# A change to a kernel

A Trainium2 kernel in raw Bass. Each change is traced through the code before it is run; then its result is given, and at the end why.

## The inputs

From the reference program:

~~~python
D_MODEL = 1024
BATCH = 1
SEQ = 256
DEPTH = 2
DEC_BATCH = 8
DEC_SEQ = 1
PAST_LEN = 2048
PAGE_SIZE = 128
POOL_WIDTH = D_MODEL // 2
LRU_WIDTH = D_MODEL - POOL_WIDTH
MIX_WIDTH = POOL_WIDTH + LRU_WIDTH
IN_WIDTH = POOL_WIDTH + 2 * LRU_WIDTH
POOL_WINDOWS = (2, 4, 8, 16)
N_POOL_GROUPS = len(POOL_WINDOWS)
POOL_GROUP_DIM = POOL_WIDTH // N_POOL_GROUPS
POOL_BUF = max(POOL_WINDOWS) - 1
N_LRU_HEADS = 8
LRU_HEAD_DIM = LRU_WIDTH // N_LRU_HEADS
CONV_WIDTH = 4
LRU_C = 8.0
D_FF = 128 * int(round(8 * D_MODEL / 3 / 128))
N_MOD = 9
ALPHA = (2 * DEPTH) ** 0.25
BETA = (8 * DEPTH) ** -0.25
LN_EPS = 1e-5
kernel_name = "hybrid_pool_rglru_macaron_deepnorm_step"
_drawn_inputs = setup_inputs
def setup_inputs(seed: int = 0) -> dict:
    key = jax.random.key(seed)
    ks = jax.random.split(key, 32)
    f32 = jnp.float32
    n = lambda k, s, sc: jax.random.normal(k, s, f32) * sc
    u = jax.random.uniform(ks[20], (DEPTH, LRU_WIDTH), f32, 0.9, 0.999)
    s = u ** (1.0 / LRU_C)
    lam = jnp.log(s) - jnp.log1p(-s)
    return {
        "x_prompt": n(ks[0], (BATCH, SEQ, D_MODEL), 1.0),
        "x_sample": n(ks[1], (DEC_BATCH, DEC_SEQ, D_MODEL), 1.0),
        "state_pool": n(ks[2], (DEPTH, DEC_BATCH, POOL_BUF, POOL_WIDTH), 1.0),
        "state_conv": n(ks[3], (DEPTH, DEC_BATCH, CONV_WIDTH - 1, LRU_WIDTH), 1.0),
        "state_rglru": n(ks[4], (DEPTH, DEC_BATCH, LRU_WIDTH), 0.5),
        "c_prompt": n(ks[5], (BATCH, D_MODEL), 1.0),
        "c_sample": n(ks[6], (DEC_BATCH, D_MODEL), 1.0),
        "w_ada": n(ks[7], (DEPTH, D_MODEL, N_MOD * D_MODEL), 0.1 * D_MODEL ** -0.5),
        "b_ada": n(ks[8], (DEPTH, N_MOD * D_MODEL), 0.01),
        "ffn1_wgu": n(ks[9], (DEPTH, D_MODEL, 2 * D_FF), D_MODEL ** -0.5),
        "ffn1_wdown": n(ks[10], (DEPTH, D_FF, D_MODEL), BETA * D_FF ** -0.5),
        "w_in": n(ks[11], (DEPTH, D_MODEL, IN_WIDTH), D_MODEL ** -0.5),
        "w_out": n(ks[12], (DEPTH, MIX_WIDTH, D_MODEL), BETA * MIX_WIDTH ** -0.5),
        "w_pool": n(ks[13], (DEPTH, N_POOL_GROUPS, POOL_GROUP_DIM, POOL_GROUP_DIM), POOL_GROUP_DIM ** -0.5),
        "pool_scale": 1.0 + n(ks[14], (DEPTH, POOL_WIDTH), 0.1),
        "conv_w": n(ks[15], (DEPTH, CONV_WIDTH, LRU_WIDTH), CONV_WIDTH ** -0.5),
        "conv_b": n(ks[16], (DEPTH, LRU_WIDTH), 0.01),
        "w_rg_a": n(ks[17], (DEPTH, N_LRU_HEADS, LRU_HEAD_DIM, LRU_HEAD_DIM), LRU_HEAD_DIM ** -0.5),
        "b_rg_a": n(ks[18], (DEPTH, LRU_WIDTH), 0.01),
        "w_rg_x": n(ks[19], (DEPTH, N_LRU_HEADS, LRU_HEAD_DIM, LRU_HEAD_DIM), LRU_HEAD_DIM ** -0.5),
        "b_rg_x": n(ks[21], (DEPTH, LRU_WIDTH), 0.01),
        "lru_lambda": lam,
        "ffn2_wgu": n(ks[22], (DEPTH, D_MODEL, 2 * D_FF), D_MODEL ** -0.5),
        "ffn2_wdown": n(ks[23], (DEPTH, D_FF, D_MODEL), BETA * D_FF ** -0.5),
        "ln_g": 1.0 + n(ks[24], (DEPTH, 3, D_MODEL), 0.02),
        "ln_b": n(ks[25], (DEPTH, 3, D_MODEL), 0.02),
    }
def setup_inputs(seed=0):
    import zlib
    import numpy as np
    out = dict(_drawn_inputs(seed))
    spreads = {}
    factors = {'b_rg_a': 26.194, 'b_rg_x': 8.0}
    for name, (base, spread) in spreads.items():
        noise = np.random.default_rng([zlib.crc32(name.encode()), seed]).standard_normal(out[name].shape)
        drawn = base * np.exp(spread * noise) if base else spread * noise
        out[name] = __import__('jax').numpy.asarray(drawn.astype(out[name].dtype))
    for name, factor in factors.items():
        out[name] = (out[name] * factor).astype(out[name].dtype)
    return out
~~~

## The kernel

This version passes the check below. Parts that the changes do not touch are left out, as marked.

~~~python
from contextlib import ExitStack
import concourse.bass as bass
from concourse import mybir
from concourse.alu_op_type import AluOpType as ALU
ACT = mybir.ActivationFunctionType
F32 = mybir.dt.float32
F32R = mybir.dt.float32r
AX_X = mybir.AxisListType.X
P = 128
SLOTS = 3
ADA_SLOTS = 4
WINDOWS = (2, 4, 8, 16)
class Own:
    def __init__(self, eng, sem):
        self.eng, self.sem, self.n = eng, sem, 0
    def did(self, ins):
        ins.then_inc(self.sem, 1)
        self.n += 1
    def wait(self):
        self.eng.wait_ge(self.sem, self.n)
# ... lines 21 to 23 left out
def trunk(nc: bass.Bass, x_prompt, x_sample, state_pool, state_conv, state_rglru, c_prompt, c_sample,
# ... lines 25 to 27 left out
    DEPTH, D, _ = w_in.shape
    TP = x_prompt.shape[1]
    B = x_sample.shape[0]
    T = TP + B
    DT = D // P
    FT = ffn1_wdown.shape[1] // P
    WT = pool_scale.shape[1] // P
    BUF = state_pool.shape[2]
    CW = conv_w.shape[1]
    NMOD = w_ada.shape[2] // D
    HD = w_rg_a.shape[2]
    C = 1 + B
# ... lines 40 to 43 left out
    UP_UNITS, DOWN_UNITS, IN_UNITS, OUT_UNITS = FT, 12, 6, 6
    UNITS = 2 * (UP_UNITS + DOWN_UNITS) + IN_UNITS + OUT_UNITS
    UP = (0, UP_UNITS + DOWN_UNITS + IN_UNITS + OUT_UNITS)
    DOWN = (UP[0] + UP_UNITS, UP[1] + UP_UNITS)
    IN = DOWN[0] + DOWN_UNITS
    OUT = IN + IN_UNITS
    ALL_UNITS = DEPTH * UNITS
# ... lines 51 to 57 left out
        return 16 * P
    S1, SC1, G1, S2, SC2, G2, S3, SC3, G3 = range(NMOD)
# ... lines 60 to 82 stand in the diff
    with ExitStack() as ctx:
        def sb(name, shape, dt=F32, c=ctx):
            return c.enter_context(nc.sbuf_tensor(name, shape, dt))
        def sem(name):
            return ctx.enter_context(nc.semaphore(name))
# ... lines 88 to 90 left out
        ada_raw = sb("ada_raw", [P, ADA_SLOTS, DT // 2, D // 2])
        x = sb("x", [P, DT, T])
        z = sb("z", [P, DT, T])
        with ExitStack() as c0:
            m_hi = sb("m_hi", [P, DT, T], F32R, c0)
        sqs = sb("sqs", [P, DT, T])
        m_lo = sb("m_lo", [P, DT, T], F32R)
# ... lines 98 to 112 left out
            sq = sb("sq", [P, DT, T], c=c3)
# ... lines 114 to 130 left out
        part = sb("part", [P, HALVES, P])
        coef = sb("coef", [P, 2, DT, C])
        spare = sb("spare", [P, 1])
        mod = sb("mod", [P, NMOD, DT, C])
        cT = sb("cT", [P, DT, 32])
# ... lines 136 to 141 stand in the diff
        s_rows = sb("s_rows", [P, WT * P])
        pT = sb("pT", [P, DEPTH, NMOD * DT + 6 * DT])
        qT = sb("qT", [P, DEPTH, 9 * WT])
# ... lines 145 to 150 left out
        wp = sb("wp", [P, WT, P])
        wg = sb("wg", [P, 2, WT, P])
        bank = [ctx.enter_context(nc.psum_tensor(f"bank{i}", [P, 512], F32)) for i in range(8)]
        MEAN, VAR = 4, 5
        ROWS = 2
        GATES = ((0, 0, 4), (0, 1, 5), (1, 0, 0), (1, 1, 1), (0, 2, 2), (0, 3, 3), (1, 2, 0), (1, 3, 1))
        def bias_mod(l):
            return pT[:, l, 0:NMOD * DT].rearrange("p (v m) -> p v m", v=NMOD)
# ... lines 159 to 166 left out
        PSC, CB, BA, BX, LAM = 0, 5, 6, 7, 8
# ... lines 168 to 170 left out
        param_landed = [sem(f"param_landed{l}") for l in range(DEPTH)]
        w_landed = [sem(f"w_landed{i}") for i in range(SLOTS)]
        ada_landed = [sem(f"ada_landed{i}") for i in range(ADA_SLOTS)]
# ... lines 174 to 178 left out
        units_done = sem("units_done")
# ... lines 180 to 183 left out
        ada_used = sem("ada_used")
        hi_split = sem("hi_split")
        gate_done = sem("gate_done")
# ... lines 187 to 198 stand in the diff
        first_sum = sem("first_sum")
# ... lines 200 to 208 left out
        rstd_ready = sem("rstd_ready")
# ... lines 210 to 216 stand in the diff
        gates_read = sem("gates_read")
# ... lines 218 to 229 left out
        rows_ready = sem("rows_ready")
# ... lines 231 to 236 stand in the diff
        fin_copied = sem("fin_copied")
# ... lines 238 to 246 left out
        def ready(eng, g):
            eng.wait_ge(lo_split, g + 1)
        block = ctx.enter_context(nc.Block())
        @block.sync
        def _(sync):
            def load_unit(g):
                l, u, slot = g // UNITS, g % UNITS, g % SLOTS
                if g >= SLOTS:
                    ready(sync, g - SLOTS)
                if u < DOWN[0] or UP[1] <= u < DOWN[1]:
                    f = int(u >= UP[1])
                    half = raw[:, slot].rearrange("p (h k c) -> p h k c", h=2, c=P)
                    for h in range(2):
                        sync.dma_start(half[:, h], gu_view[f][l, h, u - UP[f]]).then_inc(w_landed[slot], 16)
                elif u < IN or u >= DOWN[1]:
                    f = int(u >= DOWN[1])
                    pair, third = divmod(u - DOWN[f], 3)
                    dst = raw[:, slot].rearrange("p (k c) -> p k c", c=2 * P)
                    for a, b in ((0, 4), (4, 7)):
                        sync.dma_start(dst[:, a:b], down_view[f][l, third, pair, :, a:b])\
                            .then_inc(w_landed[slot], 16)
                elif u < OUT:
                    dst = raw[:, slot].rearrange("p (k c) -> p k c", c=2 * P)
                    for k in (0, 4):
                        sync.dma_start(dst[:, k:k + 4], in_view[l, u - IN, :, k:k + 4]).then_inc(w_landed[slot], 16)
                else:
                    m, n, kh = OUT_PLAN[u - OUT]
                    dst = raw[:, slot, 0:4 * n * P].rearrange("p (k c) -> p k c", c=n * P)
                    for k in (0, 2):
                        sync.dma_start(dst[:, k:k + 2],
                                       out_view[l, :, 4 * kh + k:4 * kh + k + 2, m * P:(m + n) * P])\
# ... lines 278 to 291 stand in the diff
            y_view = y_prompt.rearrange("o (a p) d -> p (o a) d", p=P)
            sync.wait_ge(fin_read, 2)
            sync.dma_start(y_view[:, :, 0:D // 2], x_rows[:, :, 0:D // 2]).then_inc(y_stored, 16)
            sync.wait_ge(fin_copied, 2)
            sync.dma_start(y_view[:, :, D // 2:D], x_rows[:, :, D // 2:D]).then_inc(y_stored, 16)
# ... lines 297 to 300 left out
        def _(pool):
            pool.memset(ident[:], 0.0).then_inc(consts, 1)
            pool.memset(mean_w[:], 1.0 / D).then_inc(consts, 1)
            pool.memset(shift_w[:], 1.0 / (4 * P)).then_inc(consts, 1)
            pool.memset(cT[:], 0.0).then_inc(consts, 1)
            pool.memset(eps[:], EPS).then_inc(consts, 1)
            pool.memset(wg[:], 0.0).then_inc(consts, 1)
# ... lines 308 to 313 left out
            pool.affine_select(out=ident[:], in_=ident[:], compare_op=ALU.not_equal, fill=1.0, base=0,
# ... lines 315 to 330 stand in the diff
            def load_heads(l):
                load(l, wp[:], w_pool[l].rearrange("g c d -> c g d"))
                for k, a in enumerate((w_rg_a, w_rg_x)):
# ... lines 334 to 343 stand in the diff
            def finish_x(l, i):
# ... lines 345 to 347 left out
                for m in range(DT):
                    pool.wait_ge(less_mean, n * DT + m + 1)
                    pool.tensor_tensor(x[:, m], z[:, m], rstd[:], ALU.mult).then_inc(x_scaled, 1)
                    pool.wait_ge(x_scaled, n * DT + m + 1)
                    pool.tensor_scalar(x[:, m], x[:, m], ln_g_of(l, i)[:, m:m + 1], ln_b_of(l, i)[:, m:m + 1],
                                       ALU.mult, ALU.add).then_inc(x_ready, 1)
# ... lines 354 to 369 left out
            pool.wait_ge(stored, DEPTH * 2 * 16)
            pool.wait_ge(rows_stored, DEPTH * 6 * 16)
        N_CONSTS = 7 + WT + sum(w - 1 for w in WINDOWS)
        @block.tensor
        def _(pe):
            def transpose_rows(out, rows):
                return pe.transpose(out, rows, ident[0:rows.shape[0], 0:rows.shape[0]])
            pe.wait_ge(consts, N_CONSTS)
            pe.wait_ge(c_silu, 1)
            for m in range(DT):
                t = transpose_rows(bank[0][:, m * C:(m + 1) * C], c_rows[:, m * P:(m + 1) * P])
            t.then_inc(init_out, 1)
            pe.wait_ge(x_landed, 32)
# ... lines 383 to 393 stand in the diff
                mm = pe.matmul(out, lo, r_hi, start=False, stop=stop)
                if stop and done is not None:
                    mm.then_inc(done, 1)
                return mm
            def weight(slot, i):
                return w_hi[:, slot, i * P:(i + 1) * P], w_lo[:, slot, i * P:(i + 1) * P]
            def stat(out, w, src, start, stop):
# ... lines 401 to 411 stand in the diff
                        pe.wait_ge(ada_landed[c], (a + 1) * 16)
                    for g in range(4):
                        mm = pe.matmul(b[32 * g:32 * g + 32, 0:P], cT[:, k, :],
                                       ada_raw[:, c, k % 4, g * P:(g + 1) * P], start=k == 0, stop=k == DT - 1,
                                       tile_position=(0, 32 * g))
# ... lines 417 to 429 stand in the diff
            def beside(g):
                if g in FIRST_HALF:
                    ada_part(FIRST_HALF[g], 0)
# ... lines 433 to 436 left out
            def keep_warm(b, n):
                for _ in range(n):
                    pe.matmul(b[:, 0:P], ident[:], ident[:], start=True, stop=True)
            def prepare(l, b0, b1):
                for m in range(WT):
# ... lines 442 to 463 stand in the diff
                    if n >= 3:
                        pe.wait_ge(gate_read, turn - 2)
                    for k in range(DT):
                        product(bank[b][:, 0:T], *weight(g % SLOTS, k), m_hi[:, k], m_lo[:, k],
                                k == 0, k == DT - 1, gate_done)
                    if n >= 3:
                        pe.wait_ge(up_read, turn - 2)
# ... lines 471 to 480 stand in the diff
                h0_turn = (2 * l + f) * FT
# ... lines 482 to 532 left out
            def turn_rows(l):
                for i, (src, end) in enumerate(((up, BUF + T), (ul, CW - 1 + T), (hs, T))):
                    for m in range(WT):
                        mm = pe.matmul(bank[ROWS][32 * i:32 * i + 32, m * P:(m + 1) * P],
                                       src[:, m, end - 32:end], ident[:], start=True, stop=True,
                                       tile_position=(0, 32 * i))
                mm.then_inc(rows_out, 1)
            def mixer(l, vector):
                g0 = l * UNITS + IN
                ready(pe, g0)
                ready(pe, g0 + 1)
                for k in range(DT):
                    pe.wait_ge(m_ready, l * MODS + DT + k + 1)
                    for u in range(2):
                        for i in range(2):
                            mm = product(bank[2 * u + i][:, 0:T], *weight((g0 + u) % SLOTS, 2 * k + i),
                                         m_hi[:, k], m_lo[:, k], k == 0, k == DT - 1,
                                         units_done if i else None)
                ada_turns(vector)
                for u in range(2, IN_UNITS):
                    if u == 5:
                        pe.wait_ge(gates_read, l * 2 + 1)
                        pe.wait_ge(param_landed[l], N_PARAM * 16)
                        for i, (kind, m, b) in enumerate(GATES):
                            if i in (0, 4):
                                pe.wait_ge(xc_ready, l * 2 + i // 4 + 1)
                            if i >= 6:
# ... lines 560 to 566 left out
                    for i in range(2):
                        for k in range(DT):
                            mm = product(bank[2 * (u % 3) + i][:, 0:T], *weight((g0 + u) % SLOTS, 2 * k + i),
                                         m_hi[:, k], m_lo[:, k], k == 0, k == DT - 1)
                    mm.then_inc(units_done, 1)
# ... lines 572 to 576 left out
                gap = vector + 1
# ... lines 578 to 580 left out
                g0 = l * UNITS + OUT
                pe.wait_ge(ypool_done, l * WT + WT)
                pe.wait_ge(gates_read, l * 2 + 2)
                for i, (m0, w, kh) in enumerate(OUT_PLAN):
                    ready(pe, g0 + i)
# ... lines 586 to 592 stand in the diff
                        for k in range(4):
                            mm = product(bank[m0 + m][:, 0:T], *weight((g0 + i) % SLOTS, k * w + m),
                                         m_hi[:, 4 * kh + k], m_lo[:, 4 * kh + k],
                                         kh == 0 and k == 0, kh == 1 and k == 3)
# ... lines 597 to 613 stand in the diff
                vector = l * NMOD + (S3, SC3)[l]
                ada_part(vector, 0)
# ... lines 616 to 619 left out
                    keep_warm(bank[6], 12)
# ... lines 621 to 635 stand in the diff
                    c = (2 * (m % 2) + a) * P
                    t = pe.transpose(bank[m // 2][:, c:c + P], x[:, m, a * P:(a + 1) * P], ident[:])
# ... lines 638 to 640 left out
        def _(act):
            act.dma_start(c_rows[0:1, :], c_prompt).then_inc(c_landed, 16)
            act.dma_start(c_rows[1:C, :], c_sample).then_inc(c_landed, 16)
# ... lines 644 to 655 left out
            def ada_copy(a, h):
                act.wait_ge(ada_used, a * CHUNKS + 2 * h + 2)
                act.activation(part[:, h], bank[ADA_BANK[a][h]][:, 0:P], ACT.Copy).then_inc(part_ready, 1)
            def ada_copies(a):
                ada_copy(a, 0)
                ada_copy(a, 1)
# ... lines 662 to 666 left out
            def square(out, src, ready, count):
                act.wait_ge(ready, count)
                act.activation(out, src, ACT.Square).then_inc(squared, 1)
            def deviation(n):
                act.wait_ge(var_ready, n // 3 * 2 + n % 3 // 2 + 1)
                act.activation(rstd[:], rstd[:], ACT.Sqrt, bias=eps[:]).then_inc(std_ready, 1)
# ... lines 673 to 675 left out
            def high(l, i):
                n = 3 * l + i - 1
                first = (l * 3 + i) * DT
                for m in range(DT):
                    act.wait_ge(scaled, n * DT + m + 1)
# ... lines 681 to 704 stand in the diff
                    if n:
                        split(g + 2)
                    beside(g - 1)
                    act.wait_ge(gate_done, turn + 1)
                    act.activation(gate_act[:], bank[2 * (n % 3)][:, 0:T], ACT.Silu).then_inc(gate_read, 1)
                    act.wait_ge(up_read, turn + 1)
                    act.activation(h_hi[:, n], h_full[:], ACT.Copy).then_inc(h_hi_done, 1)
# ... lines 712 to 730 left out
            def mixer(l, vector):
# ... lines 732 to 779 left out
                act.activation(m_hi[:, WT:], z[:, WT:], ACT.Copy).then_inc(m_hi_done, 1)
# ... lines 781 to 788 left out
                act.activation(s_rows[0:96], bank[ROWS][0:96, :], ACT.Copy).then_inc(rows_ready, 1)
                if l:
# ... lines 791 to 803 stand in the diff
                down_phase(l, 0)
                split(l * UNITS + IN + 2)
# ... lines 806 to 816 left out
            for m in range(DT):
                act.wait_ge(scaled, 5 * DT + m + 1)
                act.activation(x[:, m], x[:, m], ACT.Identity, bias=ln_b_of(1, 2)[:, m:m + 1]).then_inc(final_x, 1)
# ... lines 820 to 825 left out
        def _(dve):
            own = Own(dve, vector_steps)
            dve.wait_ge(consts, N_CONSTS)
# ... lines 829 to 835 stand in the diff
                if g >= ALL_UNITS:
                    return
                n = width(g)
# ... lines 839 to 860 stand in the diff
                    finish_vector(FIRST_HALF[g - 2])
            def coefficients(l, i):
# ... lines 863 to 869 stand in the diff
                own.did(dve.tensor_tensor(coef[:, 1], coef[:, 1], mod[:, shift], ALU.add))
# ... lines 871 to 889 stand in the diff
            def residual(tiles, gate, base, done):
                own.wait()
# ... lines 892 to 895 left out
                own.wait()
                for m, b in tiles:
                    dve.tensor_tensor(z[:, m, TP:T], stmp[:, m], base[:, m, TP:T], ALU.add).then_inc(done, 1)
# ... lines 899 to 905 left out
            def normalise(l, i, late):
                n = l * 3 + i
                ln, lm = (l, i + 1) if i < 2 else (l + 1, 0)
                first = highs(ln, lm)
# ... lines 910 to 912 left out
                def full(m):
                    dve.scalar_tensor_tensor(sq[:, m, 0:TP], z[:, m, 0:TP], coef[:, 0, m, 0:1], rstd[:, 0:TP],
                                             ALU.mult, ALU.mult).then_inc(scaled, 1)
                def low(m):
                    dve.wait_ge(m_hi_done, first + (m + 2 if m else 1))
# ... lines 918 to 920 left out
                full(0)
                own.then(dve.tensor_tensor(samples, z[:, :, TP:T], rstd[:, TP:T].unsqueeze(1).broadcast_to([P, DT, B]),
# ... lines 923 to 929 stand in the diff
                   .then_inc(m_ready, 1)
                full(1)
                for m in range(2, DT):
# ... lines 933 to 936 left out
                    low(m - 1).then_inc(m_ready, 1)
                low(DT - 1).then_inc(m_ready, 1)
            def negative_lambda(l):
                own.did(dve.tensor_scalar(sp[:, 2], q_of(l, LAM), -1.0, None, ALU.mult))
                own.wait()
                dve.tensor_tensor(sp[:, 3], sp[:, 2], q_of(l, LAM), ALU.min).then_inc(lam_ready, 1)
                dve.wait_ge(lam_ready, l + 1)
            def softplus(l):
# ... lines 945 to 952 left out
                for d in (15, 13, 11, 9, 7, 5, 3):
                    own.then(dve.scalar_tensor_tensor(p, p, 1.0 / d, z2, ALU.add, ALU.mult))
                own.then(dve.scalar_tensor_tensor(p, p, 1.0, zz, ALU.add, ALU.mult))
# ... lines 956 to 967 stand in the diff
                for m in range(WT):
                    own.did(dve.tensor_copy(uls[:, l, m, :, 0:CW - 1],
                                            turned[:, m, 0:B * (CW - 1)].rearrange("p (b t) -> p b t", b=B)))
                dve.tensor_copy(h0[:, l], turned[:, :, 24:24 + B]).then_inc(prep_read, 1)
                for m in range(WT):
                    o = dve.tensor_copy(us[:, l, m, :, 0:BUF],
                                        b0[:, m * B * BUF:(m + 1) * B * BUF].rearrange("p (b t) -> p b t", b=B))
                    if m < WT - 1:
                        own.did(o)
                    else:
                        o.then_inc(prep_read, 1)
            def up_phase(l, f):
                for n in range(UP_UNITS):
                    g, turn = l * UNITS + UP[f] + n, (2 * l + f) * FT + n
                    if n:
                        split(g + 2)
# ... lines 984 to 992 stand in the diff
                    dve.tensor_tensor(h_full[:], gate_act[:], bank[2 * (n % 3) + 1][:, 0:T], ALU.mult)\
                       .then_inc(up_read, 1)
                    dve.wait_ge(h_hi_done, turn + 1)
                    dve.tensor_tensor(h_lo[:, n], h_full[:], h_hi[:, n].bitcast(F32), ALU.subtract)\
                       .then_inc(h_ready, 1)
# ... lines 998 to 1053 left out
            def mixer(l, vector):
# ... lines 1055 to 1167 left out
                for m in (2, 3, 4, 5, 6, 7):
                    if m in (4, 7):
                        dve.wait_ge(units_done, g0 + (5 if m == 4 else 6))
# ... lines 1171 to 1174 left out
                    if m < 5:
                        dve.wait_ge(evicted, n * DT + m + 1)
                        own.wait()
# ... lines 1178 to 1181 left out
                    dve.tensor_tensor(z[:, a:a + 2], z[:, a:a + 2], wide(bank[MEAN][:, 0:T], 2), ALU.subtract)\
                       .then_inc(less_mean, 2)
# ... lines 1184 to 1206 stand in the diff
                down_phase(l, 0)
# ... lines 1208 to 1261 left out
~~~

## The check

Each version is built for the chip and then run in the instruction-level simulator with its race detector on. The run must end, and the outputs must be finite and agree with the reference within bounds. A version can fail by a data race, a semaphore race, a deadlock, NaN or inf, wrong values, a read of memory that it has not written, or a refusal by the build. The simulator fills memory that was never written with NaN and refuses most reads of bytes that still belong to an earlier tile. The race detector takes semaphore waits and drains, with what follows from them, as order. Queue order serves between TensorE's matmuls and transposes, except in the row-tile case below; on another engine it does not order a compute instruction's write after an earlier compute instruction's read, whatever the distance. It also counts as data races, when nothing orders them, two engines on one PSUM bank and 32-partition quadrant, reads included; two matmuls from different row tiles of one tiling mode into one bank and quadrant; and two Pool instructions in which different Q7 cores both read or both write the same 16 partitions, the cores being counted from each operand's start partition. A wait on an engine's compute instruction covers its earlier compute instructions. Most reads of SBUF or PSUM bytes last written under another tensor's name are refused, padding included.

## Change 1, to the kernel above

~~~diff
--- before.py
+++ after.py
@@ -60,23 +60,26 @@
     CHUNKS = 4
     HALVES = 2
     VECTORS = DEPTH * NMOD
-    AFTER = {2: (7, 1), 3: (14, 1), 4: (20, 1), 5: (26, 1), 6: (32, 0), 7: (38, 0), 8: (52, 1), 9: (60, 1),
+    AFTER = {2: (9, 1), 3: (15, 1), 4: (20, 1), 5: (26, 1), 6: (32, 0), 7: (38, 0), 8: (53, 1), 9: (60, 1),
              10: (68, 1), 11: (77, 0), 12: (85, 1), 13: (92, 1), 14: (98, 1), 15: (104, 1), 16: (110, 0),
              17: (122, 0)}
     FIRST_HALF = {AFTER[a][0]: a for a in AFTER if AFTER[a][1]}
-    ADA_BANK = {a: (6, 7, 6, 6) for a in range(VECTORS)}
-    ADA_BANK[0], ADA_BANK[1] = (6, 7, 3, 3), (6, 7, 6, 5)
-    ADA_BANK[17] = (0, 1, 6, 6)
-    LOAD_BEHIND = {2: (4, 5)}
+    ADA_BANK = {a: (6, 7, 6) for a in range(2, VECTORS)}
+    ADA_BANK[17] = (0, 1, 6)
+    LOAD_BEHIND = {2: (5, 6)}
     for a in range(3, VECTORS):
         first, apart = AFTER[a - 1]
         LOAD_BEHIND[a] = (first + 6, first + 6 + apart)
+    LOAD_BEHIND[8], LOAD_BEHIND[17] = (47, 48), (115, 116)
     BEHIND = {}
     for a, units in LOAD_BEHIND.items():
         for h, u in enumerate(units):
             BEHIND.setdefault(u, []).append((a, h))
-    N_PARAM = 17
-    N_ROWS = 12
+    SLICE = 2 * P
+    SLICES = D // SLICE
+    N_BIAS = 3
+    N_ROWS = 9
+    N_PARAM = N_ROWS + 5
     STATS = 3 * DEPTH
     MODS = 3 * DT + 2
     HIGHS = 3 * (DT + 1) + 2
@@ -136,6 +139,7 @@
         ident = sb("ident", [P, P])
         mean_w = sb("mean_w", [P, P])
         shift_w = sb("shift_w", [P, P])
+        sum_w = sb("sum_w", [P, 32])
         eps = sb("eps", [P, 1])
         stmp = sb("stmp", [P, DT, B])
         inv_head = sb("inv_head", [P, WT, 16])
@@ -187,12 +191,15 @@
         h_hi_done = sem("h_hi_done")
         h_ready = sem("h_ready")
         scaled = sem("scaled")
-        m_full = sem("m_full")
         m_hi_done = sem("m_hi_done")
         m_ready = sem("m_ready")
         part_ready = sem("part_ready")
         mod_out = sem("mod_out")
-        half_out = sem("half_out")
+        slice_part = sem("slice_part")
+        slice_out = sem("slice_out")
+        slice_read = sem("slice_read")
+        bias_out = sem("bias_out")
+        bias_landed = sem("bias_landed")
         mod_read = sem("mod_read")
         prep_out = sem("prep_out")
         prep_read = sem("prep_read")
@@ -210,7 +217,6 @@
         less_mean = sem("less_mean")
         x_scaled = sem("x_scaled")
         x_ready = sem("x_ready")
-        coef_ready = sem("coef_ready")
         sample_full = sem("sample_full")
         up_copied = sem("up_copied")
         ul_copied = sem("ul_copied")
@@ -231,6 +237,7 @@
         c_silu = sem("c_silu")
         init_out = sem("init_out")
         init_read = sem("init_read")
+        init_read_act = sem("init_read_act")
         final_x = sem("final_x")
         fin_out = sem("fin_out")
         fin_read = sem("fin_read")
@@ -278,14 +285,21 @@
                             .then_inc(w_landed[slot], 16)
             def load_ada(a, chunks):
                 for c in chunks:
-                    if a:
-                        sync.wait_ge(ada_used, (a - 1) * CHUNKS + c + 1)
+                    sync.wait_ge(ada_used, (a - 1) * CHUNKS + c + 1)
                     sync.dma_start(ada_raw[:, c], ada_view[a // NMOD, a % NMOD, c // 2, c % 2])\
                         .then_inc(ada_landed[c], 16)
-            load_ada(0, range(CHUNKS))
-            load_unit(0)
-            load_ada(1, range(CHUNKS))
-            for g in range(1, ALL_UNITS):
+            def load_slice(i):
+                c, first = i % ADA_SLOTS, i % 2 * D + i // 2 * SLICE
+                if i >= ADA_SLOTS:
+                    sync.wait_ge(ada_used, i - ADA_SLOTS + 1)
+                sync.dma_start(ada_raw[:, c].rearrange("p k d -> p (k d)").rearrange("p (k d) -> p k d", d=SLICE),
+                               w_ada[0].rearrange("(k p) d -> p k d", p=P)[:, :, first:first + SLICE])\
+                    .then_inc(ada_landed[c], 16)
+            for i in range(2 * SLICES):
+                load_slice(i)
+                if i in (1, 3):
+                    load_unit(i // 2)
+            for g in range(2, ALL_UNITS):
                 load_unit(g)
                 for a, h in BEHIND.get(g, ()):
                     load_ada(a, (2 * h, 2 * h + 1))
@@ -315,16 +329,18 @@
                                pattern=[[-1, P]], channel_multiplier=1).then_inc(consts, 1)
             def load(l, dst, src):
                 pool.dma_start(dst, src).then_inc(param_landed[l], 16)
+            lw = lambda a, l: a[l].rearrange("(r c) -> r c", c=P)
+            nb, nl = NMOD * DT, 3 * DT
+            def load_bias(l):
+                for dst, src in ((p_rows[l][0:nb, :], lw(b_ada, l)),
+                                 (p_rows[l][nb:nb + nl, :], ln_g[l].rearrange("i (r c) -> (i r) c", c=P)),
+                                 (p_rows[l][nb + nl:nb + 2 * nl, :], ln_b[l].rearrange("i (r c) -> (i r) c", c=P))):
+                    pool.dma_start(dst, src).then_inc(bias_landed, 16)
             def load_rows(l):
-                lw = lambda a: a[l].rearrange("(r c) -> r c", c=P)
-                nb, nl = NMOD * DT, 3 * DT
-                load(l, p_rows[l][0:nb, :], lw(b_ada))
-                load(l, p_rows[l][nb:nb + nl, :], ln_g[l].rearrange("i (r c) -> (i r) c", c=P))
-                load(l, p_rows[l][nb + nl:nb + 2 * nl, :], ln_b[l].rearrange("i (r c) -> (i r) c", c=P))
-                load(l, q_rows[l][0:WT, :], lw(pool_scale))
+                load(l, q_rows[l][0:WT, :], lw(pool_scale, l))
                 load(l, q_rows[l][WT:5 * WT, :], conv_w[l].rearrange("k (r c) -> (k r) c", c=P))
                 for i, a in ((5, conv_b), (6, b_rg_a), (7, b_rg_x), (8, lru_lambda)):
-                    load(l, q_rows[l][i * WT:(i + 1) * WT, :], lw(a))
+                    load(l, q_rows[l][i * WT:(i + 1) * WT, :], lw(a, l))
                 load(l, st_rows[l][0:B * BUF, :], state_pool[l].rearrange("b t d -> (b t) d"))
                 load(l, r_rows[l][0:B * (CW - 1), :], state_conv[l].rearrange("b t d -> (b t) d"))
                 load(l, r_rows[l][24:24 + B, :], state_rglru[l])
@@ -334,10 +350,13 @@
                     for e in range(2):
                         heads = a[l].rearrange("(m e) i j -> e i m j", e=2)[e]
                         load(l, wg[HD * e:HD * (e + 1), k, :, HD * e:HD * (e + 1)], heads)
+            load_bias(0)
+            ready(pool, 1)
             load_rows(0)
+            load_bias(1)
+            load_rows(1)
+            ready(pool, 5)
             load_heads(0)
-            ready(pool, 3)
-            load_rows(1)
             for l in range(DEPTH):
                 pool.dma_start(pool_sample[l, :, 0:BUF - 1], state_pool[l, :, 1:BUF]).then_inc(stored, 16)
                 pool.dma_start(conv_sample[l, :, 0:CW - 2], state_conv[l, :, 1:CW - 1]).then_inc(stored, 16)
@@ -383,11 +402,15 @@
             for m in range(DT):
                 b = bank[1 + m % 4]
                 if m >= 4:
-                    pe.wait_ge(init_read, m - 2)
+                    if m % 2:
+                        pe.wait_ge(init_read_act, (m - 3) // 2)
+                    else:
+                        pe.wait_ge(init_read, (m - 4) // 2 + 2)
                 for a in range(TP // P):
                     transpose_rows(b[:, a * P:(a + 1) * P], x_rows[:, a, m * P:(m + 1) * P])
                 transpose_rows(b[:, TP:T], xs_rows[:, m * P:(m + 1) * P]).then_inc(init_out, 1)
-            pe.wait_ge(init_read, 1 + DT)
+            pe.wait_ge(bias_landed, N_BIAS * 16)
+            transpose_rows(bank[5][:, 0:120], p_rows[0][0:120, :]).then_inc(bias_out, 1)
             def product(out, hi, lo, r_hi, r_lo, start, stop, done=None):
                 pe.matmul(out, hi, r_hi, start=start, stop=False)
                 pe.matmul(out, hi, r_lo, start=False, stop=False)
@@ -401,11 +424,12 @@
                 return pe.matmul(out[:, 0:T], w[:], src, start=start, stop=stop)
             def ada_part(a, h):
                 b = bank[ADA_BANK[a][h]]
-                if a == 3:
+                if a == 2:
                     pe.wait_ge(prep_read, 4)
-                if a > 1:
-                    pe.wait_ge(mod_read, a)
-                    pe.wait_ge(part_ready, a * HALVES + h - 1)
+                    pe.wait_ge(slice_read, 2 * SLICES)
+                else:
+                    pe.wait_ge(mod_read, a - 2)
+                    pe.wait_ge(part_ready, (a - 3) * HALVES + h + 1)
                 for k in range(DT):
                     c = 2 * h + k // 4
                     if k % 4 == 0:
@@ -417,13 +441,11 @@
                     if k % 4 == 3:
                         mm.then_inc(ada_used, 1)
             def ada_turn(a, h):
-                pe.wait_ge(part_ready, a * HALVES + h + 1)
-                b = bank[ADA_BANK[a][2 + h]]
+                pe.wait_ge(part_ready, (a - 2) * HALVES + h + 1)
+                b = bank[ADA_BANK[a][2]]
                 mm = pe.transpose(b[:, (h + 1) * P:(h + 2) * P], part[:, h], ident[:])
                 if h:
                     mm.then_inc(mod_out, 1)
-                elif a == 1:
-                    mm.then_inc(half_out, 1)
             def ada_turns(a):
                 ada_turn(a, 0)
                 ada_turn(a, 1)
@@ -442,22 +464,59 @@
                     transpose_rows(b0[:, m * 120:(m + 1) * 120], st_rows[l][0:B * BUF, m * P:(m + 1) * P])
                 for m in range(WT):
                     transpose_rows(b1[:, m * 32:(m + 1) * 32], r_rows[l][:, m * P:(m + 1) * P])
-                transpose_rows(b1[:, 128:248], p_rows[l][0:120, :])
+                if l:
+                    transpose_rows(b1[:, 128:248], p_rows[l][0:120, :])
                 transpose_rows(b1[:, 248:284], q_rows[l][0:36, :]).then_inc(prep_out, 1)
-            def up_phase(l, f, together, vector):
+            def products(l, f, k):
                 g0 = l * UNITS + UP[f]
-                for j in range(together):
-                    ready(pe, g0 + j)
-                for k in range(DT):
-                    pe.wait_ge(m_ready, l * MODS + f * (DT + 2 + DT) + k + 1)
-                    for j in range(together):
-                        product(bank[2 * j][:, 0:T], *weight((g0 + j) % SLOTS, k), m_hi[:, k], m_lo[:, k],
-                                k == 0, k == DT - 1, gate_done)
-                        product(bank[2 * j + 1][:, 0:T], *weight((g0 + j) % SLOTS, DT + k), m_hi[:, k], m_lo[:, k],
-                                k == 0, k == DT - 1, units_done)
+                pe.wait_ge(m_ready, l * MODS + f * (DT + 2 + DT) + k + 1)
+                for j in range(2):
+                    product(bank[2 * j][:, 0:T], *weight((g0 + j) % SLOTS, k), m_hi[:, k], m_lo[:, k],
+                            k == 0, k == DT - 1, gate_done)
+                    product(bank[2 * j + 1][:, 0:T], *weight((g0 + j) % SLOTS, DT + k), m_hi[:, k], m_lo[:, k],
+                            k == 0, k == DT - 1, units_done)
+            def slices(q):
+                for i in (2 * q, 2 * q + 1):
+                    b, src = bank[6 + i % 2], ada_raw[:, i % ADA_SLOTS].rearrange("p k d -> p (k d)")
+                    pe.wait_ge(ada_landed[i % ADA_SLOTS], (i // ADA_SLOTS + 1) * 16)
+                    if i >= 2:
+                        pe.wait_ge(slice_read, i - 1)
+                    for k in range(DT):
+                        g = k % 4
+                        mm = pe.matmul(b[32 * g:32 * g + 32, 0:SLICE], cT[:, k, :],
+                                       src[:, k * SLICE:(k + 1) * SLICE], start=k < 4, stop=k >= 4,
+                                       tile_position=(0, 32 * g))
+                    mm.then_inc(ada_used, 1)
+                for i in (2 * q, 2 * q + 1):
+                    pe.wait_ge(slice_part, i + 1)
+                    for j in range(2):
+                        mm = pe.matmul(bank[6 + i % 2][:, SLICE + 32 * j:SLICE + 32 * j + 32], part[:, j],
+                                       sum_w[:], start=True, stop=True)
+                    mm.then_inc(slice_out, 1)
+            def first_units():
+                slices(0)
+                pe.wait_ge(init_read, 1 + DT // 2)
+                pe.wait_ge(init_read_act, DT // 2)
+                ready(pe, 0)
+                for q in range(1, SLICES):
+                    slices(q)
+                    if q == 1:
+                        ready(pe, 1)
+                    products(0, 0, 2 * q - 2)
+                    products(0, 0, 2 * q - 1)
+                products(0, 0, DT - 2)
+                products(0, 0, DT - 1)
+            def up_phase(l, f, vector):
+                g0 = l * UNITS + UP[f]
+                if l == 0 and f == 0:
+                    first_units()
+                else:
+                    ready(pe, g0 + 1)
+                    for k in range(DT):
+                        products(l, f, k)
                 if vector is not None:
                     ada_turns(vector)
-                for n in range(together, UP_UNITS):
+                for n in range(2, UP_UNITS):
                     g, turn = g0 + n, (2 * l + f) * FT + n
                     b = 2 * (n % 3)
                     ready(pe, g)
@@ -471,10 +530,14 @@
                     for k in range(DT):
                         product(bank[b + 1][:, 0:T], *weight(g % SLOTS, DT + k), m_hi[:, k], m_lo[:, k],
                                 k == 0, k == DT - 1, units_done)
-                    if l == 0 and f == 0 and n == 11:
-                        pe.wait_ge(param_landed[1], N_ROWS * 16)
-                        pe.wait_ge(mod_read, 3)
-                        prepare(1, bank[6], bank[7])
+                    if l == 0 and f == 0 and n in (5, 7):
+                        pe.wait_ge(param_landed[n // 7], N_ROWS * 16)
+                        if n == 5:
+                            pe.wait_ge(slice_read, 2 * SLICES)
+                        else:
+                            pe.wait_ge(prep_read, 2)
+                            pe.wait_ge(bias_landed, DEPTH * N_BIAS * 16)
+                        prepare(n // 7, bank[6], bank[7])
                     beside(g)
             def down_phase(l, f):
                 n = l * 3 + 2 * f
@@ -586,7 +649,7 @@
                     if i == 1 and l == 0:
                         ada_turns(gap)
                     if i == 2 and l == 0:
-                        pe.wait_ge(mod_read, gap + 1)
+                        pe.wait_ge(mod_read, gap - 1)
                     if i % 3 == 0:
                         pe.wait_ge(m_ready, l * MODS + 2 * DT + kh + 1)
                     for m in range(w):
@@ -597,17 +660,7 @@
                         if kh and m < w - 1:
                             mm.then_inc(tile_done, 1)
                     mm.then_inc(units_done, 1)
-            ada_part(0, 0)
-            ada_part(0, 1)
-            ada_turns(0)
-            ada_part(1, 0)
-            pe.wait_ge(param_landed[0], N_PARAM * 16)
-            prepare(0, bank[0], bank[1])
-            ada_turn(1, 0)
-            ada_part(1, 1)
-            ada_turn(1, 1)
-            pe.wait_ge(prep_read, 2)
-            up_phase(0, 0, 1, None)
+            up_phase(0, 0, None)
             for l in range(DEPTH):
                 down_phase(l, 0)
                 ffn_stats(l, 0)
@@ -621,15 +674,15 @@
                 else:
                     ada_part(17, 0)
                     ada_part(17, 1)
-                    pe.wait_ge(part_ready, VECTORS * HALVES)
+                    pe.wait_ge(part_ready, (VECTORS - 2) * HALVES)
                 pe.wait_ge(rows_ready, l + 1)
-                up_phase(l, 1, 2, 17 if l else None)
+                up_phase(l, 1, 17 if l else None)
                 down_phase(l, 1)
                 ffn_stats(l, 1)
                 if l == 0:
                     ada_part(11, 0)
                     ada_part(11, 1)
-                    up_phase(1, 0, 2, 11)
+                    up_phase(1, 0, 11)
             for m in range(DT):
                 pe.wait_ge(final_x, m + 1)
                 for a in range(TP // P):
@@ -681,24 +734,18 @@
                     act.activation(m_hi[:, m, 0:TP], sq[:, m, 0:TP], ACT.Identity, bias=coef[:, 1, m, 0:1])\
                        .then_inc(m_hi_done, 1)
                     if m == 0:
-                        act.wait_ge(sample_full, n + 3)
+                        act.wait_ge(sample_full, n + 1 + SLICES)
                         act.activation(m_hi[:, :, TP:T], sq[:, :, TP:T], ACT.Copy).then_inc(m_hi_done, 1)
-            def first_input(piece, m0, n):
-                def full(m):
-                    act.activation(sq[:, m, 0:TP], x[:, m, 0:TP], ACT.Identity, scale=coef[:, 0, m, 0:1],
-                                   bias=coef[:, 1, m, 0:1]).then_inc(m_full, 1)
-                def high_part(m):
-                    act.wait_ge(m_full, m + 1)
+            def slice_copy(i):
+                act.wait_ge(ada_used, i + 1)
+                if i:
+                    act.wait_ge(slice_out, i)
+                act.activation(part[:].rearrange("p h d -> p (h d)"), bank[6 + i % 2][:, 0:SLICE], ACT.Copy)\
+                   .then_inc(slice_part, 1)
+            def slice_high(q):
+                act.wait_ge(sample_full, q + 1)
+                for m in (2 * q, 2 * q + 1):
                     act.activation(m_hi[:, m], sq[:, m], ACT.Copy).then_inc(m_hi_done, 1)
-                act.wait_ge(coef_ready, piece + 1)
-                full(m0)
-                act.wait_ge(sample_full, piece + 1)
-                high_part(m0)
-                full(m0 + 1)
-                for m in range(m0 + 2, m0 + n):
-                    full(m)
-                    high_part(m - 1)
-                high_part(m0 + n - 1)
             def up_phase(l, f):
                 for n in range(UP_UNITS):
                     g, turn = l * UNITS + UP[f] + n, (2 * l + f) * FT + n
@@ -791,13 +838,21 @@
                     ada_copies(17)
                 act.wait_ge(var_out, l * 3 + 2)
                 act.activation(rstd[:], bank[VAR][:, 0:T], ACT.Sqrt, bias=eps[:]).then_inc(std_ready, 1)
-            ada_copies(0)
+            for m in range(1, DT, 2):
+                act.wait_ge(init_out, 2 + m)
+                act.activation(x[:, m], bank[1 + m % 4][:, 0:T], ACT.Copy).then_inc(init_read_act, 1)
+            slice_copy(0)
+            slice_copy(1)
             split(0)
-            ada_copy(1, 0)
-            first_input(0, 0, 4)
-            ada_copy(1, 1)
-            first_input(1, 4, 4)
+            slice_high(0)
+            slice_copy(2)
+            slice_copy(3)
             split(1)
+            slice_high(1)
+            for q in range(2, SLICES):
+                slice_copy(2 * q)
+                slice_copy(2 * q + 1)
+                slice_high(q)
             split(2)
             up_phase(0, 0)
             for l in range(DEPTH):
@@ -829,7 +884,9 @@
             dve.wait_ge(init_out, 1)
             dve.tensor_copy(cT[:, :, 0:C], bank[0][:, 0:DT * C].rearrange("p (m c) -> p m c", c=C))\
                .then_inc(init_read, 1)
-            for m in range(DT):
+            own.did(dve.tensor_reduce(sum_w[:], ident[:].rearrange("p (g c) -> p c g", g=4), AX_X, ALU.add))
+            own.wait()
+            for m in range(0, DT, 2):
                 dve.wait_ge(init_out, 2 + m)
                 dve.tensor_copy(x[:, m], bank[1 + m % 4][:, 0:T]).then_inc(init_read, 1)
             def split(g):
@@ -839,22 +896,15 @@
                 dve.wait_ge(hi_split, g + 1)
                 dve.tensor_tensor(w_lo[:, g % SLOTS, 0:n], raw[:, g % SLOTS, 0:n],
                                   w_hi[:, g % SLOTS, 0:n].bitcast(F32), ALU.subtract).then_inc(lo_split, 1)
-            def half_turned(a, h):
-                return bank[ADA_BANK[a][2 + h]][:, (h + 1) * P:(h + 2) * P]\
-                    .rearrange("p (m c) -> p m c", c=32)[:, :, 0:C]
-            def bias(a, m0, n):
-                return bias_mod(a // NMOD)[:, a % NMOD, m0:m0 + n].unsqueeze(2).broadcast_to([P, n, C])
             def finish_vector(a):
-                v = a % NMOD
-                dve.wait_ge(mod_out, a + 1)
-                if a == 1:
-                    dve.tensor_tensor(mod[:, v, 4:8], half_turned(a, 1), bias(a, 4, 4), ALU.add).then_inc(mod_read, 1)
-                else:
-                    both = bank[ADA_BANK[a][2]][:, P:3 * P].rearrange("p (m c) -> p m c", c=32)[:, :, 0:C]
-                    dve.tensor_tensor(mod[:, v], both, bias(a, 0, DT), ALU.add).then_inc(mod_read, 1)
+                l, v = a // NMOD, a % NMOD
+                dve.wait_ge(mod_out, a - 1)
+                turned = bank[ADA_BANK[a][2]][:, P:3 * P].rearrange("p (m c) -> p m c", c=32)[:, :, 0:C]
+                dve.tensor_tensor(mod[:, v], turned, bias_mod(l)[:, v].unsqueeze(2).broadcast_to([P, DT, C]),
+                                  ALU.add).then_inc(mod_read, 1)
                 if v in (G1, G2, G3):
                     factor = (1.0 if v == G2 else 0.5) / ALPHA
-                    dve.wait_ge(mod_read, a + 1)
+                    dve.wait_ge(mod_read, a - 1)
                     own.did(dve.tensor_scalar(mod[:, v], mod[:, v], factor, factor, ALU.mult, ALU.add))
             def beside(g):
                 if g - 2 in FIRST_HALF:
@@ -863,7 +913,7 @@
                 shift, scale = ((S1, SC1), (S2, SC2), (S3, SC3))[i]
                 norm = (l, i - 1) if i else (l - 1, 2)
                 g, b = (a.unsqueeze(2).broadcast_to([P, DT, C]) for a in (ln_g_of(*norm), ln_b_of(*norm)))
-                dve.wait_ge(mod_read, l * NMOD + scale + 1)
+                dve.wait_ge(mod_read, l * NMOD + scale - 1)
                 own.wait()
                 own.did(dve.tensor_tensor(coef[:, 0], mod[:, scale], g, ALU.mult))
                 own.then(dve.tensor_tensor(coef[:, 1], mod[:, scale], b, ALU.mult))
@@ -871,19 +921,24 @@
             def highs(l, i):
                 before = {0: 0, 1: DT + 1, 2: 2 * (DT + 1) + 2, 3: 2 * (DT + 1)}[i]
                 return l * HIGHS + before - (1 if l + i else 0)
-            def first_coefficients(m0, n):
-                t = slice(m0, m0 + n)
-                own.wait()
-                own.did(dve.tensor_copy(coef[:, 1, t], mod[:, S1, t]))
-                dve.tensor_copy(coef[:, 0, t], mod[:, SC1, t]).then_inc(coef_ready, 1)
-            def first_samples(piece, m0, n):
-                t = slice(m0, m0 + n)
-                dve.wait_ge(coef_ready, piece + 1)
+            def slice_input(q):
+                t = slice(2 * q, 2 * q + 2)
+                for i, v in ((2 * q, S1), (2 * q + 1, SC1)):
+                    turned = bank[6 + i % 2][:, SLICE:SLICE + 64].rearrange("p (m c) -> p m c", c=32)[:, :, 0:C]
+                    dve.wait_ge(slice_out, i + 1)
+                    dve.tensor_tensor(coef[:, 1 - v, t], turned,
+                                      bias_mod(0)[:, v, t].unsqueeze(2).broadcast_to([P, 2, C]), ALU.add)\
+                       .then_inc(slice_read, 1)
+                dve.wait_ge(slice_read, 2 * q + 2)
+                dve.wait_ge(init_read_act, DT // 2)
+                for m in (2 * q, 2 * q + 1):
+                    own.did(dve.tensor_scalar(sq[:, m, 0:TP], x[:, m, 0:TP], coef[:, 0, m, 0:1], coef[:, 1, m, 0:1],
+                                              ALU.mult, ALU.add))
                 own.then(dve.tensor_tensor(sq[:, t, TP:T], x[:, t, TP:T], coef[:, 0, t, 1:C], ALU.mult))
                 dve.tensor_tensor(sq[:, t, TP:T], sq[:, t, TP:T], coef[:, 1, t, 1:C], ALU.add)\
                    .then_inc(sample_full, 1)
-            def first_lows(m0, n):
-                for m in range(m0, m0 + n):
+            def slice_low(q):
+                for m in (2 * q, 2 * q + 1):
                     dve.wait_ge(m_hi_done, m + 1)
                     dve.tensor_tensor(m_lo[:, m], sq[:, m], m_hi[:, m].bitcast(F32), ALU.subtract)\
                        .then_inc(m_ready, 1)
@@ -923,7 +978,7 @@
                                            ALU.mult))
                 own.then(dve.tensor_tensor(samples, samples, coef[:, 0, :, 1:C], ALU.mult))
                 dve.tensor_tensor(samples, samples, coef[:, 1, :, 1:C], ALU.add).then_inc(sample_full, 1)
-                dve.wait_ge(sample_full, n + 3)
+                dve.wait_ge(sample_full, n + 1 + SLICES)
                 own.did(low(0))
                 dve.wait_ge(m_hi_done, first + 2)
                 dve.tensor_tensor(m_lo[:, :, TP:T], samples, m_hi[:, :, TP:T].bitcast(F32), ALU.subtract)\
@@ -956,12 +1011,15 @@
                 own.then(dve.scalar_tensor_tensor(p, p, 2.0, sp[:, 2], ALU.mult, ALU.add))
                 own.did(dve.tensor_scalar(c8, p, LRU_C, None, ALU.mult))
                 own.did(dve.tensor_scalar(nc8, p, -LRU_C, None, ALU.mult))
-            def take_parameters(l, b0, b1):
-                dve.wait_ge(prep_out, l + 1)
-                own.did(dve.tensor_copy(pT[:, l], b1[:, 128:248]))
+            def take_bias(l, turned):
+                own.did(dve.tensor_copy(pT[:, l], turned))
                 own.wait()
                 scales = bias_mod(l)[:, SC1::SC2 - SC1]
                 own.did(dve.tensor_scalar(scales, scales, 1.0, None, ALU.add))
+            def take_parameters(l, b1):
+                dve.wait_ge(prep_out, l + 1)
+                if l:
+                    take_bias(l, b1[:, 128:248])
                 own.did(dve.tensor_copy(qT[:, l], b1[:, 248:284]))
             def take_states(l, b0, b1):
                 turned = b1[:, 0:WT * 32].rearrange("p (m r) -> p m r", r=32)
@@ -984,9 +1042,9 @@
                     beside(g - 1)
                     if l and n == 3:
                         finish_vector(17 if f else 11)
-                    if (l, f, n) == (0, 0, 12):
-                        take_parameters(1, bank[6], bank[7])
-                        take_states(1, bank[6], bank[7])
+                    if (l, f) == (0, 0) and n in (6, 8):
+                        take_parameters(n // 8, bank[7])
+                        take_states(n // 8, bank[6], bank[7])
                     dve.wait_ge(units_done, g + 1)
                     dve.wait_ge(gate_read, turn + 1)
                     dve.wait_ge(h_ready, turn)
@@ -1184,23 +1242,18 @@
                 coefficients(l, 2)
                 split(g0 + 7)
                 dve.wait_ge(less_mean, (n + 1) * DT)
+            dve.wait_ge(bias_out, 1)
+            take_bias(0, bank[5][:, 0:120])
+            own.wait()
+            slice_input(0)
             split(0)
-            take_parameters(0, bank[0], bank[1])
-            own.wait()
-            finish_vector(0)
-            dve.wait_ge(half_out, 1)
-            own.did(dve.tensor_tensor(mod[:, SC1, 0:4], half_turned(1, 0), bias(1, 0, 4), ALU.add))
-            dve.wait_ge(mod_read, 1)
-            first_coefficients(0, 4)
-            first_samples(0, 0, 4)
-            take_states(0, bank[0], bank[1])
-            first_lows(0, 4)
-            finish_vector(1)
-            dve.wait_ge(mod_read, 2)
-            first_coefficients(4, 4)
-            first_samples(1, 4, 4)
-            first_lows(4, 4)
+            slice_low(0)
+            slice_input(1)
             split(1)
+            slice_low(1)
+            for q in range(2, SLICES):
+                slice_input(q)
+                slice_low(q)
             split(2)
             up_phase(0, 0)
             for l in range(DEPTH):
~~~

### Trace

1. Hunks in order.
 - Constants: `AFTER`, `ADA_BANK` (three entries, from a=2), `LOAD_BEHIND`, `SLICE`=256, `SLICES`=4, `N_BIAS`=3, `N_ROWS`=9, `N_PARAM`=14.
 - New `sum_w` [P,32]. Semaphores `slice_part`, `slice_out`, `slice_read`, `bias_out`, `bias_landed`, `init_read_act` arrive; `m_full`, `half_out`, `coef_ready` go.
 - Sync: `load_slice` into `ada_raw` slots, units 0 and 1 between.
 - Pool: `load_bias`, and `load_rows` and `load_heads` behind `ready`.
 - TensorE: x transposes with split waits, bias transpose into bank 5, `slices` in banks 6 and 7, `products`, `first_units`, `prepare` at n=5 and n=7, shifted counts.
 - ScalarE: odd x copies, `slice_copy`, `slice_high`. VectorE: `sum_w`, even x copies, `take_bias`, `slice_input`, `slice_low`, shifted counts, takes at n=6 and n=8.

2. x transposes. m=4 reuses bank 1 and needs `init_read` 2 (cT, x0): (4-4)//2+2=2. m=6 needs 3. m=5 needs `init_read_act` 1, m=7 needs 2. All four match. Could `cT` or `sum_w` be read early by TensorE? The m=4 wait covers x0's copy, which stands after both writes on VectorE.

3. Slice loads. Slice i uses slot i%4, and slices 4 to 7 wait `ada_used` 1 to 4. Eight slices give `ada_used` 8 and `ada_landed` 32 per slot. Vector 2 then waits (a-1)*4+c+1 = 5+c before a load and (a+1)*16=48 before its read; both agree with slices 4+c.

4. Slice arithmetic. For k=0..3, start is set once in each quadrant g; k=4..7 accumulate there. `part` row 32g+c holds the partial of quadrant g. `sum_w[p,c]` is 1 for p%32==c, so `part.T @ sum_w` is the sum over g, at columns 256..319. The second start clears only bits, and its columns are disjoint.

5. Banks 6 and 7. Does slice 2 overwrite slice 0's result under VectorE? It waits `slice_read` 1, met by slice 0's read. ScalarE reads bank 6 after `ada_used` 1 while TensorE works on bank 7; TensorE returns to bank 6 only after `slice_part` 1. `slice_copy(1)` waits `slice_out` 1 before it rewrites `part`. No two engines meet in one bank.

6. Input chain. `take_bias` waits inside itself, which also covers the even x copies; the `own.wait()` before `slice_input(0)` covers the scale increment. `init_read_act` 4 covers odd x. v=0 goes to `coef[:,1]` and v=1 to `coef[:,0]`. `sample_full` rises 4 times, so n+1+4 replaces n+1+2. `m_hi_done` reaches 8 as before.

7. Could the start deadlock? TensorE `slices(0)` needs ScalarE copies 0 and 1, which come first. `ready(pe,0)` needs VectorE `split(0)`, after `slice_input(0)` on `slice_out` 2, already issued. For q=1, ScalarE does copies 2 and 3, `split(1)`, `slice_high(1)`; VectorE does input 1, `split(1)`, low 1; TensorE then waits `m_ready` 1 to 4. q=3 feeds products 4 and 5, and the tail takes 6 and 7. The chain moves.

8. Later counts. Vector a gives `mod_out` and `mod_read` a-1. `ada_part(3)` waits `mod_read` 1 and `part_ready` 1 or 2, which are vector 2's; the last, a=17, waits 15. For a=4 the loads stand behind units 21 and 22, needing `lo_split` 19 and 20, while its halves run at g=20 and 21; those splits do not depend on these halves.

9. Bias semaphore. TensorE waits `bias_landed` 48 of a final 96. Can `load_bias(1)` fill it? Pool issues that after `ready(pool, 1)`, that is `lo_split` 2. VectorE's `split(1)` follows its wait on `bias_out`, which TensorE raises after its own 48 wait. The later three increments are ordered behind that wait.

10. `param_landed[0]`. `load_rows(0)` has 2+4 q loads, one st and two r loads: 9 DMAs, 144. `load_heads(0)` adds 1+4 = 5 DMAs on the same semaphore, to 224. The old code waited `param_landed[0], N_PARAM * 16`, the whole sum. The new one waits `param_landed[n // 7], N_ROWS * 16` at n=5, which is 144 of 224. Are the heads' increments behind that wait?

11. Heads are issued after `ready(pool, 5)`: `lo_split` 6, VectorE's `split(5)`. VectorE calls `split(g + 2)` at n=3. TensorE's own `ready(pe, g)` for n=5 waits the same `lo_split` 6, then runs unit 5's products and only then waits 144. So Pool may issue the heads before TensorE reaches the wait. Pool waits for none of the rows' completions, and VectorE consumes nothing of them until `take_parameters(0)` at n=6.

12. Does one queue order the completions? Under "Queues, rings and completion order" and the two-DMAs rule, the Trainium skill says that completion is not in order of issue, that engines finish independently, and that increments of a later DMA can fill the count for an earlier one. So 144 can be made of heads' increments while, say, `r_rows[0]` or `q_rows[0]` is still landing, and `prepare(0)` reads those. The wait can be met by different increments.

13. Layer 1 for comparison: `param_landed[1]` is waited at 144 at n=7. The printed part of Pool issues only `load_rows(1)` before its loop; where heads 1 are issued is left out. `bias_landed` 96 there is the full sum.

14. `prepare(0)` at n=5 writes banks 6 and 7 after `slice_read` 8; n=7 waits `prep_read` 2, from n=6. Vector 2 at g=9 waits `prep_read` 4, from n=8. These waits form no cycle. Whether the row buffers share bytes with anything written by then stands in left-out lines.

15. Weighing. Slices, counts and banks close. The unclosed place is the 144 wait on `param_landed[0]`, with five same-semaphore DMAs unordered against it; the ordering exists for `bias_landed` and is missing here. In time the rows probably land first, so the values would likely be right, but the detector goes by order. The forecast is a semaphore race at n=5 of the first up phase; the doubt is whether the detector treats DMAs of one queue as ordered.

Verdict before the run: it fails with a semaphore race (chance of passing: 30 in 100).

### Result

The version failed with a semaphore race.

~~~text
SemaphoreRace: PE (I-1390) waits for semaphore $102 param_landed0 >= 144, which can be met by Pool (I-710) (incremented it to 16), Pool (I-711) (incremented it to 32), Pool (I-712) (incremented it to 48), Pool (I-713) (incremented it to 64), Pool (I-714) (incremented it to 80), Pool (I-715) (incremented it to 96), Pool (I-716) (incremented it to 112), Pool (I-717) (incremented it to 128), Pool (I-718) (incremented it to 144) and also by Pool (I-715) (incremented it to 96), Pool (I-716) (incremented it to 112), Pool (I-717) (incremented it to 128), Pool (I-718) (incremented it to 144), Pool (I-732) (incremented it to 160), Pool (I-733) (incremented it to 176), Pool (I-734) (incremented it to 192), Pool (I-735) (incremented it to 208), Pool (I-736) (incremented it to 224): on hardware the wait may pass after either.
~~~

## Trying a fix

Steps 10 to 12 found this fault. PE (I-1390) is the wait for 144 at n=5; Pool (I-710) to (I-718) are the nine loads of `load_rows(0)`, and (I-732) to (I-736) the five of `load_heads(0)`. The heads must be issued behind that wait.

~~~diff
--- before.py
+++ after.py
@@ -356,5 +356,5 @@
             load_bias(1)
             load_rows(1)
-            ready(pool, 5)
+            ready(pool, 9)
             load_heads(0)
             for l in range(DEPTH):
~~~

`ready(pool, 9)` waits for `lo_split` 10, raised by VectorE's `split(9)` at n=7. That follows `take_parameters(0)` at n=6, whose `prep_out` 1 follows TensorE's wait for 144, so the head loads come after it. No printed step before `split(9)` needs the heads or later Pool work, and the mixer still waits for the full 224. The main doubt is another fault that the first one hid, perhaps in shared row buffers whose lines are left out. Chance of passing: 77 in 100.

The patched version passed the check.

The run confirms that with the heads issued behind `lo_split` 10 the check reports no race; the patched version was not run on a chip. The patch cures the fault and gives up issuing the heads from `lo_split` 6. "The heads must be issued behind that wait" is too strong: a semaphore of their own, waited for in full before the gates, would also serve. Where `load_heads(1)` is issued is left out.

## Why change 1 failed

The rule is in the message and on the Trainium skill's DMA page: completion does not follow issue order, and a later DMA's increments can fill an earlier one's count. Before the change TensorE waited for `N_PARAM * 16` with 17 DMAs, the whole sum, before `prepare(0)`. A chip could therefore transpose rows that have not landed; not run.

The trace in hindsight. Steps 10 to 12 decided it, and they hold.

Step 7 is false where it says "TensorE then waits `m_ready` 1 to 4". At q=1 the calls are `products(0, 0, 0)` and `products(0, 0, 1)`, which wait for 1 and 2; 3 and 4 come at q=2. Its conclusion that the chain moves stands.

The result settles step 15's doubt for this wait: the checker does not take the increments of these DMAs of one queue on `param_landed[0]` as ordered. The patched version leaves the slices, banks and shifted counts as they are, so those closures hold in the simulator. Steps 13 and 14 left the place of `load_heads(1)` and the sharing of row buffers to lines left out. "The rows probably land first" was a guess; not run.

To carry over. When a change splits one wait for all DMAs on a semaphore into an earlier partial wait, add up every increment that semaphore can get. Unless the remaining DMAs are issued only after that wait, or after the increments that it counts, give the partial count a semaphore of its own or wait for the full sum.
